# A change to a kernel

A Trainium2 kernel in Tile for eight cores. Each change is traced through the code before it is run; then its result is given, and at the end why.

## The inputs

From the reference program:

~~~python
D_MODEL = 1024
BATCH = 1
SEQ = 512
DEPTH = 1
GRID_W = 64
N_META = 16
NA_HEADS = 8
NA_HEAD_DIM = 64
NA_WIN_ROWS = 8
NA_WIN_COLS = 16
DIFF_HEADS = 4
DIFF_HEAD_DIM = 64
NA_WIDTH = NA_HEADS * NA_HEAD_DIM
DIFF_WIDTH = DIFF_HEADS * 2 * DIFF_HEAD_DIM
N_BRANCH = 2
IN_SPLITS = (NA_WIDTH, NA_WIDTH, NA_WIDTH, DIFF_WIDTH, DIFF_WIDTH, DIFF_WIDTH, D_MODEL, D_MODEL)
IN_COLS = sum(IN_SPLITS)
D_FF = -(-(8 * D_MODEL) // (3 * 256)) * 256
Q_BLOCK = 128
ROPE_THETA = 10000.0
NORM_EPS = 1e-6
SUBLN_EPS = 1e-5
kernel_name = "hybrid_natten_diffattn_gated_block"
_drawn_inputs = setup_float32
def setup_float32(seed: int = 0) -> dict:
    key = jax.random.key(0)
    ks = jax.random.split(key, 20)
    f32 = jnp.float32
    def nrm(k, shape, scale):
        return jax.random.normal(k, shape, f32) * scale
    return {
        "x": nrm(ks[0], (BATCH, SEQ, D_MODEL), 1.0),
        "meta_tokens": nrm(ks[1], (N_META, D_MODEL), 1.0),
        "mix_norm": 1.0 + nrm(ks[2], (DEPTH, D_MODEL), 0.02),
        "w_in": nrm(ks[3], (DEPTH, D_MODEL, IN_COLS), D_MODEL ** -0.5),
        "na_rpb": nrm(ks[4], (DEPTH, NA_HEADS, 2 * NA_WIN_ROWS - 1, 2 * NA_WIN_COLS - 1), 0.1),
        "lambda_q1": nrm(ks[5], (DEPTH, DIFF_HEAD_DIM), 0.1),
        "lambda_k1": nrm(ks[6], (DEPTH, DIFF_HEAD_DIM), 0.1),
        "lambda_q2": nrm(ks[7], (DEPTH, DIFF_HEAD_DIM), 0.1),
        "lambda_k2": nrm(ks[8], (DEPTH, DIFF_HEAD_DIM), 0.1),
        "diff_subln": 1.0 + nrm(ks[9], (DEPTH, 2 * DIFF_HEAD_DIM), 0.02),
        "w_na_out": nrm(ks[10], (DEPTH, NA_WIDTH, D_MODEL), NA_WIDTH ** -0.5),
        "w_diff_out": nrm(ks[11], (DEPTH, DIFF_WIDTH, D_MODEL), DIFF_WIDTH ** -0.5),
        "w_o": nrm(ks[12], (DEPTH, D_MODEL, D_MODEL), D_MODEL ** -0.5),
        "ffn_norm": 1.0 + nrm(ks[13], (DEPTH, D_MODEL), 0.02),
        "w_gate": nrm(ks[14], (DEPTH, D_MODEL, D_FF), D_MODEL ** -0.5),
        "w_up": nrm(ks[15], (DEPTH, D_MODEL, D_FF), D_MODEL ** -0.5),
        "w_down": nrm(ks[16], (DEPTH, D_FF, D_MODEL), D_FF ** -0.5),
        "final_norm": 1.0 + nrm(ks[17], (D_MODEL,), 0.02),
    }
def setup_float32(seed=0):
    import zlib
    import numpy as np
    out = dict(_drawn_inputs(seed))
    spreads = {}
    factors = {'mix_norm': 3.299,
     'na_rpb': 8.0,
     'lambda_q1': 8.0,
     'lambda_k2': 3.286,
     'diff_subln': 5.661,
     'ffn_norm': 3.968,
     'final_norm': 2.868}
    for name, (base, spread) in spreads.items():
        noise = np.random.default_rng([zlib.crc32(name.encode()), seed]).standard_normal(out[name].shape)
        drawn = base * np.exp(spread * noise) if base else spread * noise
        out[name] = __import__('jax').numpy.asarray(drawn.astype(out[name].dtype))
    for name, factor in factors.items():
        out[name] = (out[name] * factor).astype(out[name].dtype)
    return out
def setup_inputs():
    return {k: jnp.asarray(v).astype(jnp.bfloat16) for k, v in setup_float32(0).items()}
~~~

## The kernel

This version passes the check below. Parts that the changes do not touch are left out, as marked.

~~~python
import numpy as np
import ml_dtypes
import concourse.bass as bass
from concourse import mybir
BF = mybir.dt.bfloat16
FH = mybir.dt.float16
F32 = mybir.dt.float32
OP = mybir.AluOpType
AF = mybir.ActivationFunctionType
AX = mybir.AxisListType
COMPUTE = {mybir.EngineType.PE, mybir.EngineType.Activation, mybir.EngineType.DVE, mybir.EngineType.Pool, mybir.EngineType.SP}
GROUPS = [list(range(8))]
ALL = ("core_a", "core_b", "hbm")
PARTS = [(0, 16), (16, 32), (48, 16)]
# ... lines 15 to 23 left out
def _consts():
# ... lines 25 to 33 left out
    ropeq = np.stack([g[:, :, :, e].reshape(128, 512) for e in range(2)], 0).reshape(256, 512)
# ... lines 35 to 38 left out
    ropek = kk.reshape(128, 1056).astype(np.float16)
# ... lines 40 to 42 left out
    for y, (j, b) in enumerate([(0, 0), (1, 8), (3, 32)]):
        qc = 16 * j + qq
        cs = np.clip(qc - 8, 0, 48)
        kc = b + np.arange(32)
        ok = (kc[None, :] >= cs[:, None]) & (kc[None, :] < cs[:, None] + 16)
        m[:, 0, y] = ok
        m[:, 1, y] = np.where(ok, 0.0, -1e30)
    tabb = np.concatenate([eye, eye[::-1], m.reshape(128, 192), np.tile(np.eye(32), (4, 4)), np.tile(np.eye(16), (8, 4))], 1).astype(ml_dtypes.bfloat16)
    return tabh, ropek, ropeq.astype(np.float16), tabb
# ... lines 52 to 60 stand in the diff
    ropeq_d = nc.inline_tensor(ropeq_np, name="ropeq")
    tabb_d = nc.inline_tensor(tabb_np, name="tabb")
    x = ins["x"][0]
    w_in = ins["w_in"][0].rearrange("(k p) c -> p k c", p=128)
    def kp(ap):
        return ap.rearrange("(k p) c -> p k c", p=128)
    with tc.sbuf_pool(name="main", bufs=1) as P, tc.tile_pool(name="scr", bufs=1, space=bass.MemoryType.DRAM) as D:
        hg = [P.tile([128, 4, 8, 64], FH, name=f"hg{h}") for h in range(2)]
        rb = P.tile([128, 8, 64], FH, name="rb")
        rg = [P.tile([128, 8, 64], FH, name=f"rg{i}") for i in range(2)]
        ra = P.tile([128, 8, 64], FH, name="ra")
        xh = [P.tile([128, 8, 8, T], FH, name=f"xh{p}") for p, (o, T) in enumerate(PARTS)]
        r2 = P.tile([128, 8, 64], FH, name="r2")
        yr = [P.tile([128, 8, 8, T], BF, name=f"yr{p}") for p, (o, T) in enumerate(PARTS)]
        oa = [P.tile([4 * T, 8, 256], BF, name=f"oa{p}") for p, (o, T) in enumerate(PARTS)]
# ... lines 76 to 81 left out
        zd = D.tile([16, 64], BF, name="zd")
        tabh = P.tile([128, 256], FH, name="tabh_s")
        ropek = P.tile([128, 2, 528], FH, name="ropek_s")
        ropeq = P.tile([128, 2, 256], FH, name="ropeq_s")
        wn = P.tile([128, 8, 128], BF, name="wn")
        wk = P.tile([128, 8, 128], BF, name="wk")
        wq = P.tile([128, 8, 128], BF, name="wq")
        wv = P.tile([128, 8, 192], BF, name="wv")
        wga = P.tile([128, 8, 256], BF, name="wga")
        bz = P.tile([128, 8, 64], BF, name="bz")
# ... lines 92 to 94 left out
        wo = P.tile([128, 8, 1024], BF, name="wo")
        wg = P.tile([128, 8, 352], BF, name="wg")
        wu = P.tile([128, 8, 352], BF, name="wu")
        wd = P.tile([128, 3, 1024], BF, name="wd")
        hd = (pid // 2) * 128
        xr = x.rearrange("(r c) d -> r c d", r=8)
        nc.gpsimd.memset(z[:], 0.0)
        dum = P.tile([128, 1], F32, name="dum")
        nc.vector.memset(dum[:], 0.0)
# ... lines 104 to 128 stand in the diff
            nc.sync.dma_start(out=gv[8:16], in_=ins["ffn_norm"][0].rearrange("(k p) -> k p", p=128))
            nc.sync.dma_start(out=wga[:], in_=w_in[:, :, bass.ds(pid * 256 + 3072, 256)])
            nc.sync.dma_start(out=xl2[:], in_=x[bass.ds(pid * 64, 64), :])
            nc.sync.dma_start(out=wdf[:], in_=kp(ins["w_diff_out"][0]))
            nc.sync.dma_start(out=wna[:], in_=kp(ins["w_na_out"][0]))
            nc.sync.dma_start(out=wo[:, 0:8:2], in_=kp(ins["w_o"][0])[:, 0:8:2])
        def loads_after_attention():
            for i in (1, 5):
                nc.sync.dma_start(out=wo[:, i:i + 3:2], in_=kp(ins["w_o"][0])[:, i:i + 3:2])
# ... lines 138 to 140 left out
        def loads_after_merge():
            nc.sync.dma_start(out=wd[:, 0:2], in_=kp(ins["w_down"][0][0:256]))
            nc.sync.dma_start(out=wd[0:96, 2], in_=ins["w_down"][0][256:352])
            for T in (16, 32):
                for q in range(4):
                    nc.sync.dma_start(out=grow[T][T * q:T * q + T], in_=ins["final_norm"][256 * q:256 * q + 256].rearrange("(o d) -> o d", o=1).to_broadcast([T, 256]))
# ... lines 147 to 150 left out
        permh = tabh[:, 128:256]
# ... lines 152 to 157 left out
        pn = [P.tile([128, 384], FH, name=f"pn{t}") for t in range(4)]
# ... lines 159 to 161 left out
        for t in range(4):
            nc.gpsimd.memset(pn[t][:, 272:384], 0.0)
# ... lines 164 to 170 left out
        hm = P.tile([128, 8, 16], FH, name="hm")
        qN = P.tile([64, 512], FH, name="qN")
        kN = P.tile([64, 528], FH, name="kN")
        qD = P.tile([128, 256], FH, name="qD")
        kD = P.tile([128, 528], FH, name="kD")
        xT = P.tile([128, 8, 64], BF, name="xT")
        x1 = [P.tile([128, 8, T], BF, name=f"x1{p}") for p, (o, T) in enumerate(PARTS)]
        xg = [P.tile([128, 8, T], FH, name=f"xg{p}") for p, (o, T) in enumerate(PARTS)]
        rall = P.tile([64, 2], F32, name="rall")
        nc.vector.memset(rall[:], 1.0)
        nlam = P.tile([128, 1], F32, name="nlam")
        gall = P.tile([128, 17], F32, name="gall")
        gmix = P.tile([128, 8], FH, name="gmix")
        fold = {T: P.tile([4 * T, 4 * T], F32, name=f"fold{T}") for T in (16, 32)}
        nc.gpsimd.tensor_copy(fold[32][:], tabb[:, 448:576])
        nc.gpsimd.tensor_copy(fold[16][:], tabb[0:64, 576:640])
        shared = [hg[0], hg[1], rb, ra, rg[0], rg[1], r2] + xh + yr + oa
        with tc.collective(replica_groups=GROUPS, sems=16, shared_outs=[t[:] for t in shared]) as cc:
# ... lines 189 to 191 left out
            def gather(i, dst, src, pat="R p f -> S p R f"):
                inc = cc.remote_dma_broadcast_einops(dst, src, remote_sem=cc.sems[i], repeat=pat)
                cc.wait_inc(cc.sems[i], inc, acquire=[dst])
            def a2a(i, dst, src):
                inc = cc.remote_dma_broadcast_einops(flat(dst), flat(src), remote_sem=cc.sems[i], rearrange="R P S F -> S P R F")
                cc.wait_inc(cc.sems[i], inc, acquire=[dst])
            with tc.manual_schedule(engines=COMPUTE), tc.psum_pool(name="ps1", bufs=4) as PS, tc.sbuf_pool(name="w1", bufs=2) as W:
                warm = PS.tile([128, 512], F32, tag="sd", name="warm", bufs=2)
# ... lines 200 to 205 stand in the diff
                nc.vector.tensor_copy(gmix[:], pgm[:])
                dummy(2)
# ... lines 208 to 214 stand in the diff
                    gather(h, hg[h][:], hl[:, sl], "R p k f -> S p k R f")
                junk = W.tile([64, 1024], BF, tag="junk", name="junk")
                nc.scalar.activation(junk[:], xl[:], AF.Square, accum_out=rall[:, 0:1])
                junk2 = W.tile([16, 1024], BF, tag="junk", name="junk2")
                nc.scalar.activation(junk2[:], xm[:], AF.Square, accum_out=rall[0:16, 1:2])
                nc.vector.tensor_scalar(rall[:], rall[:], 1.0 / 1024, 1e-6, OP.mult, OP.add)
                nc.gpsimd.tensor_tensor(rall[:], rall[:], mhalf[0:64], OP.pow)
                dgl = W.tile([64, 80], FH, tag="dg", name="dgl")
                nc.vector.tensor_scalar(dgl[:, 0:64], identh[0:64, 0:64], rall[:, 0:1], None, OP.mult)
                nc.vector.tensor_scalar(dgl[:, 64:80], identh[0:64, 0:16], rall[:, 1:2], None, OP.mult)
                prl = PS.tile([128, 80], F32, tag="mm", name="prl")
                nc.tensor.matmul(prl[:], onesh[0:64, :], dgl[:], start=True, stop=True)
# ... lines 227 to 233 stand in the diff
                for k in range(8):
                    nc.tensor.transpose(tpm[:, k, :], xm[:, 128 * k:128 * k + 128], identb[0:16, 0:16])
                nc.vector.tensor_tensor(hm[:], tpm[:], gmix[:].unsqueeze(2).to_broadcast([128, 8, 16]), OP.mult)
                def hs(k, a=slice(0, 8), c=slice(0, 64)):
                    return hg[k // 4][:, k % 4, a, c]
                def lambdas():
                    lprod = W.tile([128, 2, 64], F32, tag="lp", name="lprod")
                    lsum = W.tile([128, 2], F32, tag="ls", name="lsum")
                    nc.vector.tensor_tensor(lprod[:], lamv[:, 0:2, :], lamv[:, 2:4, :], OP.mult)
                    nc.vector.reduce_sum(lsum[:], lprod[:], axis=AX.X)
                    nc.scalar.activation(lsum[:], lsum[:], AF.Exp)
                    nc.vector.tensor_tensor(nlam[:], lsum[:, 1:2], lsum[:, 0:1], OP.subtract)
# ... lines 246 to 320 stand in the diff
                def small(name):
                    return W.tile([128, 1], F32, tag=name, name=name, bufs=4)
                def na_scores(j):
                    s = PS.tile([128, 272], F32, tag="mm", name="sn")
                    lhs = qN[:, 128 * j:128 * j + 128]
                    nc.tensor.matmul(s[:, 0:256], lhs, kN[:, 64 * BAND[j]:64 * BAND[j] + 256], start=True, stop=False)
                    nc.tensor.matmul(s[:, 0:256], flip, bt[:, KIND[j]].rearrange("p b r c -> p (b r c)"), start=False, stop=True)
                    nc.tensor.matmul(s[:, 256:272], lhs, kN[:, 512:528], start=True, stop=True)
                    st["n", j] = s
                def expo(s, n, p):
                    nm = small("nm")
                    nc.vector.tensor_reduce(nm[:], s[:, 0:n], AX.X, OP.max, negate=True)
                    sm = small("sm")
                    nc.scalar.activation(p[:, 0:n], s[:, 0:n], AF.Exp, bias=nm[:], accum_out=sm[:])
                    return sm
                def na_exp(j):
                    st["ns", j] = expo(st["n", j], 272, pn[j])
                def na_norm(j):
                    sm = st["ns", j]
                    nc.vector.reciprocal(sm[:], sm[:])
                    nc.vector.tensor_scalar(pn[j][:, 0:272], pn[j][:, 0:272], sm[:], None, OP.mult)
                def na_transpose(j):
                    tpp = PS.tile([128, 3, 128], FH, tag="mm", name="tpn")
                    for kb in range(3):
                        nc.tensor.transpose(tpp[:, kb, :], pn[j][:, 128 * kb:128 * kb + 128], identh)
                    (nc.vector.tensor_copy if j % 2 == 0 else nc.scalar.copy)(ptn[:, j], tpp[:])
                def df_scores(t, c):
                    lo = 64 * c
                    s = PS.tile([128, 1024], F32, tag="sd", name="s", bufs=2)
                    qs = qD[lo:lo + 64, 128 * t:128 * t + 128]
                    nc.tensor.matmul(s[:, 0:512], qs, kD[lo:lo + 64, 0:512], start=True, stop=True)
                    nc.tensor.matmul(s[:, 512:528], qs, kD[lo:lo + 64, 512:528], start=True, stop=True)
                    st["d", t, c] = s
                def df_exp(t, c):
                    p = W.tile([128, 528], FH, tag=f"pc{c}", name="pc")
                    st["ds", t, c] = expo(st["d", t, c], 528, p)
                    st["dp", t, c] = p
# ... lines 358 to 365 stand in the diff
                    tpp = PS.tile([128, 5, 128], FH, tag="mm", name="tpd")
                    for kb in range(5):
                        nc.tensor.transpose(tpp[:, kb, :], pa[t][:, 128 * kb:128 * kb + 128], identh)
                    (nc.scalar.copy if t == 0 else nc.vector.tensor_copy)(ptd[:, :, t, :], tpp[:])
                def ht(k, i):
                    return hs(k, slice(i, i + 2)).rearrange("p a b -> p (a b)")
                def v_odd():
                    pvn = PS.tile([128, 3, 64], F32, tag="mm", name="pvn")
                    for i in range(3):
                        for k in range(8):
                            nc.tensor.matmul(pvn[:, i, :], ht(k, 2 * i + 1), wv[:, k, 0:64], start=k == 0, stop=k == 7)
                    for i in range(3):
                        nc.scalar.activation(vn[:, 2 * i + 1, :], pvn[:, i, :], AF.Copy, scale=rc[:, 2 * i + 1:2 * i + 2])
                def v_even(i):
                    pvd = PS.tile([128, 192], F32, tag="mm", name="pvd")
# ... lines 381 to 383 left out
                def v_meta():
                    pvm = PS.tile([16, 192], F32, tag="mm", name="pvm")
                    for k in range(8):
                        nc.tensor.matmul(pvm[:], hm[:, k, :], wv[:, k, :], start=k == 0, stop=k == 7)
                    nc.scalar.activation(vtm[0:16, :], pvm[:], AF.Copy, scale=rc[0:16, 7:8])
                def gate_mm(i, lo=0, hi=8):
                    if lo == 0:
                        st["g", i] = PS.tile([128, 512], F32, tag="mm", name="pg")
                    pg = st["g", i]
                    for k in range(lo, hi):
                        nc.tensor.matmul(pg[:], wga[:, k, 128 * i:128 * i + 128], hs(k), start=k == 0, stop=k == 7)
                def gate_out(i):
                    gt = W.tile([128, 512], F32, tag="gt", name="gt")
                    nc.vector.tensor_tensor(gt[:], st["g", i][:], rbf, OP.mult)
                    for u in range(2):
# ... lines 399 to 465 stand in the diff
                        i = BAND[j] + 2 * kb
                        lhs = vtm[:, 0:64] if kb == 2 else va[:, i // 2, 0:64] if i % 2 == 0 else vn[:, i, :]
                        nc.tensor.matmul(pon[:, 2 * j:2 * j + 2].rearrange("p s c -> p (s c)"), lhs, ptn[:, j, kb, :], start=kb == 0, stop=kb == 2)
                nc.vector.tensor_tensor(ma[:, :, 0:32].rearrange("p s (b c) -> p b s c", c=4), od[:].rearrange("p (b s c) -> p b s c", b=8, c=4),
                                        prb[:].rearrange("p (b s c) -> p b s c", b=8, c=4), OP.mult)
                for u in range(2):
                    (nc.vector.tensor_copy if u == 0 else nc.scalar.copy)(
                        ma[64 * u:64 * u + 64, :, 32:64].rearrange("p s (b c) -> p b s c", c=4), pon[:].rearrange("p b (s c) -> p b s c", c=8)[:, :, :, 4 * u:4 * u + 4])
# ... lines 474 to 478 left out
                gate_mm(1)
# ... lines 480 to 482 left out
                tpx = PS.tile([128, 8, 64], BF, tag="mm", name="tpx")
                for k in range(8):
                    nc.tensor.transpose(tpx[:, k, :], xl2[:, 128 * k:128 * k + 128], identb[0:64, 0:64])
                nc.scalar.copy(xT[:], tpx[:])
            with tc.manual_schedule(engines=COMPUTE), tc.psum_pool(name="ps2", bufs=1, reuse_waits="tile") as PS, tc.sbuf_pool(name="w2", bufs=1) as W:
# ... lines 488 to 491 left out
                pdf = PS.tile([128, 8, 64], F32, name="pdf")
                pna = [PS.tile([128, 4, 64], F32, name=f"pna{g}") for g in range(2)]
# ... lines 494 to 496 left out
                mm = []
                for g in range(2):
# ... lines 499 to 503 left out
                    nc.vector.scalar_tensor_tensor(m2[:], rg[g][:, 4:8], 1.0, pdf[:, g::2], OP.add, OP.mult)
                    m1 = W.tile([128, 4, 64], F32, name=f"m1{g}")
                    nc.vector.scalar_tensor_tensor(m1[:], rg[g][:, 0:4], 1.0, pna[g][:], OP.add, OP.mult)
                    mm.append(W.tile([128, 4, 64], BF, name=f"mm{g}"))
                    nc.vector.tensor_tensor(mm[g][:], m1[:], m2[:], OP.add)
                px = PS.tile([128, 8, 64], F32, name="px")
                for kg in range(2):
                    for d in range(8):
                        for k in range(4):
                            nc.tensor.matmul(px[:, d, :], wo[:, 2 * k + kg, 128 * d:128 * d + 128], mm[kg][:, k, :].rearrange("p (h b c) -> p b h c", h=2, c=4),
                                             start=kg == 0 and k == 0 and d == 0, stop=kg == 1 and k == 3 and d == 7, skip_group_check=True)
                warm = PS.tile([128, 512], F32, name="warm2")
                def dummy(n):
                    for i in range(n):
                        nc.tensor.matmul(warm[:], onesb[:, 0:128], onesb[:], start=True, stop=True)
                dummy(8)
                xsq = W.tile([128, 8, 64], BF, name="xsq")
                for p, (o, T) in enumerate(PARTS):
                    sl = slice(o, o + T)
                    nc.vector.scalar_tensor_tensor(x1[p][:], px[:, :, sl], 0.5, xT[:, :, sl], OP.mult, OP.add)
                    nc.vector.tensor_tensor(xg[p][:], x1[p][:], gall[:, 8:16].unsqueeze(2).to_broadcast([128, 8, T]), OP.mult)
# ... lines 525 to 529 left out
                pr = PS.tile([64, 1], F32, name="pr")
# ... lines 531 to 533 left out
                nc.vector.tensor_scalar(rx[:], pr[:], 1.0 / 1024, 1e-6, OP.mult, OP.add)
                nc.gpsimd.tensor_tensor(rx[:], rx[:], mhalf[0:64, 0:1], OP.pow)
                dummy(4)
                dg3 = W.tile([64, 64], FH, name="dg3")
                nc.vector.tensor_scalar(dg3[:], identh[0:64, 0:64], rx[:], None, OP.mult)
                prx = PS.tile([128, 64], F32, name="prx")
                nc.tensor.matmul(prx[:], onesh[0:64, :], dg3[:], start=True, stop=True)
                rxb = W.tile([128, 64], FH, name="rxb")
                nc.scalar.copy(rxb[:], prx[:])
# ... lines 543 to 545 left out
                dummy(7)
            with tc.psum_pool(name="ps3", bufs=3, reuse_waits="tile") as PS, tc.sbuf_pool(name="w3", bufs=2) as W:
                act, un, red = {}, {}, {}
                def mm(p, f):
                    o, T = PARTS[p]
                    m = 128 if f < 2 else 96
                    if f == 0:
                        act[p] = W.tile([128, 3, 8 * T], BF, tag=f"act{p}", name="act", bufs=1)
                    pgu = PS.tile([128, 2, 8, T], F32, tag="pg", name="pgu")
# ... lines 555 to 558 left out
                def e1(p, f):
                    o, T = PARTS[p]
                    m = 128 if f < 2 else 96
                    rv = r2[:, :, o:o + T]
                    gs = W.tile([128, 8, T], F32, tag="gs", name="gs")
                    nc.vector.tensor_tensor(gs[:m], un[p, f][:m, 0], rv[:m], OP.mult)
                    th = W.tile([128, 8, T], F32, tag="th", name="th")
                    nc.scalar.activation(th[:m], gs[:m], AF.Tanh, scale=0.5)
                    gr = W.tile([128, 8, T], F32, tag="gr", name="gr")
                    nc.gpsimd.tensor_tensor(gr[:m], gs[:m], rv[:m], OP.mult)
                    un[p, f, 1] = th, gr
                def e2(p, f):
                    o, T = PARTS[p]
                    m = 128 if f < 2 else 96
                    th, gr = un[p, f, 1]
                    sg = W.tile([128, 8, T], F32, tag="sg", name="sg")
                    nc.vector.scalar_tensor_tensor(sg[:m], th[:m], 1.0, gr[:m], OP.add, OP.mult)
                    nc.vector.scalar_tensor_tensor(act[p][:m, f, :].rearrange("p (s t) -> p s t", s=8), sg[:m], 0.5, un[p, f][:m, 1], OP.mult, OP.mult)
                def down(p, hook=None):
                    o, T = PARTS[p]
                    ym = W.tile([128, 8, 8, T], BF, tag=f"ym{p}", name="ym", bufs=1)
                    pys = {}
                    steps = [(0, 0), (0, 1), (1, 0), (1, 1), (2, 0), (2, 1), (0, 2), (1, 2), (2, 2), (3, 0), (3, 1), (3, 2)]
                    for d, f in steps:
                        if hook is not None and (d, f) == (0, 2):
                            hook()
                        if f == 0:
                            pys[d] = PS.tile([128, 2, 8 * T], F32, tag="py", name="py")
                        py = pys[d]
                        m = 128 if f < 2 else 96
                        for e in range(2):
                            nc.tensor.matmul(py[:, e], wd[:m, f, 256 * d + 128 * e:256 * d + 128 * e + 128], act[p][:m, f, :],
                                             start=f == 0 and e == 0, stop=f == 2 and e == 1, skip_group_check=True)
                        if f == 2:
                            (nc.vector.tensor_copy if d % 2 == 0 else nc.scalar.copy)(ym[:, :, 2 * d:2 * d + 2, :].rearrange("p s e f -> p e s f"), py[:].rearrange("p e (s f) -> p e s f", s=8))
# ... lines 594 to 600 stand in the diff
                    yb = W.tile([128, 2, 4, T], BF, tag="yb", name="yb")
                    nc.vector.tensor_copy(yb[:], pz[:].rearrange("p (q e) t -> p e q t", e=2))
                    red[p] = yb
# ... lines 604 to 610 stand in the diff
                    ss = W.tile([n, 1], F32, tag="ss", name="ss")
                    nc.scalar.activation(junk[:], pf[:, 0:256], AF.Square, accum_out=ss[:])
                    pg = W.tile([n, 256], F32, tag="pg", name="pg4")
                    nc.vector.tensor_tensor(pg[:], pf[:, 0:256], grow[T][:], OP.mult)
                    red[p] = pf, ss, pg
                def red_c(p):
# ... lines 617 to 625 stand in the diff
                    gather(13 + p, oa[p][:], of[:])
                def store(p):
# ... lines 628 to 634 stand in the diff
                    mm(0, 1)
                    e1(0, 0)
                    mm(0, 2)
                    e1(0, 1)
                    e2(0, 0)
                    mm(1, 0)
                    e1(0, 2)
                    e2(0, 1)
                    e2(0, 2)
                    down(0)
                    e1(1, 0)
                    mm(1, 1)
                    e2(1, 0)
                    e1(1, 1)
                    mm(1, 2)
                    e2(1, 1)
                    e1(1, 2)
                    mm(2, 0)
                    e2(1, 2)
                    e1(2, 0)
                    down(1)
                    e2(2, 0)
                    mm(2, 1)
                    e1(2, 1)
                    red_a(0)
# ... lines 660 to 673 stand in the diff
                    store(2)
~~~

## The check

Each version is built for the chip and then run in the instruction-level simulator with its race detector on. The run must end, and the outputs must be finite and agree with the reference within bounds. A version can fail by a data race, a semaphore race, a deadlock, NaN or inf, wrong values, a read of memory that it has not written, or a refusal by the build. The simulator fills memory that was never written with NaN and refuses most reads of bytes that still belong to an earlier tile. Tile gives a tile its slot at its first write; tiles of one tag take their slots in the order in which the code first writes them, while other ready work may be reordered; a deadlock over slots is found when the kernel is built.

## Change 1, to the kernel above

~~~diff
--- before.py
+++ after.py
@@ -52,9 +52,7 @@
 def kernel(tc, ins, outs):
     nc = tc.nc
     pid = nc.sync.partition_id()
-    ppe = nc.tensor.partition_id()
-    pdv = nc.vector.partition_id()
-    par, ppar, vpar = [r % 2 for r in (pid, ppe, pdv)]
+    par = pid % 2
     tabh_np, ropek_np, ropeq_np, tabb_np = _consts()
     tabh_d = nc.inline_tensor(tabh_np, name="tabh")
     ropek_d = nc.inline_tensor(ropek_np, name="ropek")
@@ -104,25 +102,25 @@
         nc.scalar.activation(dum[:], dum[:], AF.Exp)
         nc.sync.dma_start(out=xl[:], in_=xr[:, bass.ds(pid * 8, 8), :])
         nc.scalar.dma_start(out=tabb[:], in_=tabb_d[:, :])
-        nc.scalar.dma_start(out=ropek[:].rearrange("p a t -> p (a t)"), in_=ropek_d[:, :])
         nc.scalar.dma_start(out=gv[0:8], in_=ins["mix_norm"][0].rearrange("(k p) -> k p", p=128))
         nc.scalar.dma_start(out=xm[:], in_=ins["meta_tokens"][:, :])
         nc.scalar.dma_start(out=tabh[:], in_=tabh_d[:, :])
         nc.gpsimd.dma_start(out=z[0:15, 16:47], in_=ins["na_rpb"][0, 0])
         for i, n in enumerate(["lambda_q1", "lambda_q2", "lambda_k1", "lambda_k2"]):
             nc.gpsimd.dma_start(out=lamv[:, i, :], in_=ins[n][0:1, :].to_broadcast([128, 64]))
+        nc.sync.dma_start(out=wn[:, :, 0:64], in_=w_in[:, :, bass.ds(pid * 64, 64)])
+        nc.sync.dma_start(out=wn[:, :, 64:128], in_=w_in[:, :, bass.ds(pid * 64 + 512, 64)])
+        nc.sync.dma_start(out=zd[:], in_=z[:])
         nc.sync.dma_start(out=wk[:], in_=w_in[:, :, bass.ds(hd + 2048, 128)])
-        nc.sync.dma_start(out=wq[:], in_=w_in[:, :, bass.ds(hd + 1536, 128)])
-        nc.sync.dma_start(out=zd[:], in_=z[:])
+        zap = zd[:]
+        for a in range(2):
+            src = bass.AP(tensor=zap.tensor, offset=zap.offset + 8 * a, ap=[[64, 8], [1, 8], [1, 512]])
+            nc.sync.dma_start(out=bz[64 * a:64 * a + 64].rearrange("p a b -> p (a b)"), in_=src)
         grow = {T: P.tile([4 * T, 256], BF, name=f"grow{T}") for T in (16, 32)}
         def late_loads():
+            nc.sync.dma_start(out=ropek[:].rearrange("p a t -> p (a t)"), in_=ropek_d[:, :])
+            nc.sync.dma_start(out=wq[:], in_=w_in[:, :, bass.ds(hd + 1536, 128)])
             nc.sync.dma_start(out=ropeq[:].rearrange("p a t -> p (a t)"), in_=ropeq_d[bass.ds(par * 128, 128), :])
-            nc.sync.dma_start(out=wn[:, :, 0:64], in_=w_in[:, :, bass.ds(pid * 64, 64)])
-            nc.sync.dma_start(out=wn[:, :, 64:128], in_=w_in[:, :, bass.ds(pid * 64 + 512, 64)])
-            zap = zd[:]
-            for a in range(2):
-                src = bass.AP(tensor=zap.tensor, offset=zap.offset + 8 * a, ap=[[64, 8], [1, 8], [1, 512]])
-                nc.sync.dma_start(out=bz[64 * a:64 * a + 64].rearrange("p a b -> p (a b)"), in_=src)
             nc.sync.dma_start(out=wv[:, :, 64:192], in_=w_in[:, :, bass.ds(hd + 2560, 128)])
             nc.sync.dma_start(out=wv[:, :, 0:64], in_=w_in[:, :, bass.ds(pid * 64 + 1024, 64)])
             nc.sync.dma_start(out=gv[16:17], in_=ins["diff_subln"][0:1, :])
@@ -200,6 +198,8 @@
                 def dummy(n):
                     for i in range(n):
                         nc.tensor.matmul(warm[:], onesb[:, 0:128], onesb[:], start=True, stop=True)
+                ppar = nc.tensor.partition_id() % 2
+                vpar = nc.vector.partition_id() % 2
                 dummy(4)
                 pgm = PS.tile([128, 8], BF, tag="mm", name="pgm")
                 nc.tensor.transpose(pgm[:], gv[0:8, :], identb[0:8, 0:8])
@@ -208,7 +208,7 @@
                 tp = PS.tile([128, 8, 64], BF, tag="mm", name="tp")
                 for k in range(8):
                     nc.tensor.transpose(tp[:, k, :], xl[:, 128 * k:128 * k + 128], identb[0:64, 0:64])
-                dummy(12)
+                dummy(6)
                 for h in range(2):
                     sl = slice(4 * h, 4 * h + 4)
                     nc.vector.tensor_tensor(hl[:, sl], tp[:, sl], gmix[:, sl].unsqueeze(2).to_broadcast([128, 4, 64]), OP.mult)
@@ -227,7 +227,7 @@
                 rl = P.tile([128, 80], FH, name="rl")
                 nc.vector.tensor_copy(rl[:], prl[:])
                 gather(2, rb[:], rl[:, 0:64])
-                nc.vector.tensor_copy(ropeq[0:1, 0, 0:1], rl[0:1, 0:1])
+                nc.vector.tensor_copy(ropek[0:1, 0, 0:1], rl[0:1, 0:1])
                 late_loads()
                 rm = rl[:, 64:80]
                 tpm = PS.tile([128, 8, 16], BF, tag="mm", name="tpm")
@@ -246,75 +246,73 @@
                     nc.vector.tensor_scalar(nlam[:], nlam[:], -0.2, None, OP.add)
                 lambdas()
                 bt = P.tile([128, 3, 4, 8, 8], BF, name="bt")
-                for y in range(3):
+                def bias(y, eng):
                     o = [16, 8, 0][y]
                     bv = bt[:, y].rearrange("p b r c -> p r b c")
                     mv = [mask[:, i, y].rearrange("p (b c) -> p b c", b=4).unsqueeze(1).to_broadcast([128, 8, 4, 8]) for i in range(2)]
-                    nc.gpsimd.tensor_tensor(bv, bz[:, :, o:o + 32].rearrange("p r (b c) -> p r b c", b=4), mv[0], OP.mult)
-                    nc.gpsimd.tensor_tensor(bv, bv, mv[1], OP.add)
+                    eng.tensor_tensor(bv, bz[:, :, o:o + 32].rearrange("p r (b c) -> p r b c", b=4), mv[0], OP.mult)
+                    eng.tensor_tensor(bv, bv, mv[1], OP.add)
+                pe = PS.tile([128, 512], F32, tag="mm", name="pe")
+                pmn = PS.tile([128, 32], F32, tag="mm", name="pmn")
                 pk = PS.tile([128, 512], F32, tag="mm", name="pk")
-                pmk = PS.tile([128, 16], F32, tag="mm", name="pmk")
-                pcol = PS.tile([128, 8], F32, tag="mm", name="pcol")
-                pq = PS.tile([128, 256], F32, tag="mm", name="pq")
+                pcol = PS.tile([128, 8], F32, tag="sd", name="pcol", bufs=2)
                 for k in range(4):
-                    nc.tensor.matmul(pk[:], wk[:, k, :], hs(k), start=k == 0, stop=False)
-                def q_proj(lo, hi):
-                    for k in range(lo, hi):
-                        nc.tensor.matmul(pq[:], wq[:, k, :], hg[k // 4][:, k % 4].rearrange("p b (r c) -> p (b r) c", c=8)[:, :, bass.ds(ppar * 4, 4)], start=k == 0, stop=k == 7)
+                    nc.tensor.matmul(pe[:], wn[:, k, :], hs(k), start=k == 0, stop=False)
                 for k in range(8):
-                    nc.tensor.matmul(pmk[:], wk[:, k, :], hm[:, k, :], start=k == 0, stop=k == 7)
-                q_proj(0, 4)
+                    nc.tensor.matmul(pmn[:, 0:16], wn[:, k, :], hm[:, k, :], start=k == 0, stop=k == 7)
                 for k in range(4, 8):
-                    nc.tensor.matmul(pk[:], wk[:, k, :], hs(k), start=False, stop=k == 7)
-                q_proj(4, 8)
-                c16 = W.tile([128, 528], FH, tag="c16", name="c16")
-                nc.scalar.copy(c16[:, 512:528], pmk[:])
-                nc.scalar.copy(c16[:, 0:512], pk[:])
+                    nc.tensor.matmul(pe[:], wn[:, k, :], hs(k), start=False, stop=k == 7)
+                for k in range(8):
+                    nc.tensor.matmul(pk[:], wk[:, k, :], hs(k), start=k == 0, stop=k == 7)
+                for k in range(8):
+                    nc.tensor.matmul(pmn[:, 16:32], wk[:, k, :], hm[:, k, :], start=k == 0, stop=k == 7)
                 rbf = rb[:].rearrange("p r c -> p (r c)")
-                rrk = W.tile([128, 2, 528], FH, tag="rrk", name="rrk")
-                nc.vector.tensor_tensor(rrk[:, :, 512:528], ropek[:, :, 512:528], rm.unsqueeze(1).to_broadcast([128, 2, 16]), OP.mult)
-                nc.vector.tensor_tensor(rrk[:, :, 0:512], ropek[:, :, 0:512], rbf.unsqueeze(1).to_broadcast([128, 2, 512]), OP.mult)
-                rrq = W.tile([128, 2, 256], FH, tag="rrq", name="rrq")
-                for a in range(2):
-                    nc.vector.tensor_tensor(rrq[:, a].rearrange("p (g c) -> p g c", c=4), ropeq[:, a].rearrange("p (g c) -> p g c", c=4),
-                                            rb[:].rearrange("p b (r c) -> p (b r) c", c=8)[:, :, bass.ds(vpar * 4, 4)], OP.mult)
                 e0 = identh[:, 0:1]
                 for i in range(7):
                     nc.tensor.matmul(pcol[:, i:i + 1], rb[:, i:i + 2, :].rearrange("p a b -> p (a b)"), e0, start=True, stop=True)
                 nc.tensor.matmul(pcol[0:16, 7:8], rm, e0, start=True, stop=True)
-                pd = PS.tile([128, 1024], F32, tag="sd", name="pd", bufs=2)
-                nc.tensor.matmul(pd[:, 0:512], permh, c16[:, 0:512], start=True, stop=True)
-                nc.tensor.matmul(pd[:, 512:528], permh, c16[:, 512:528], start=True, stop=True)
-                t1 = W.tile([128, 528], FH, tag="t1", name="t1")
-                t2 = W.tile([128, 528], FH, tag="t2", name="t2")
-                nc.vector.tensor_tensor(t1[:], c16[:], rrk[:, 0, :], OP.mult)
-                nc.vector.tensor_tensor(t2[:], pd[:, 0:528], rrk[:, 1, :], OP.mult)
-                nc.vector.tensor_tensor(kD[:], t1[:], t2[:], OP.add)
-                c16q = W.tile([128, 256], FH, tag="c16q", name="c16q")
-                nc.scalar.copy(c16q[:], pq[:])
+                bias(1, nc.gpsimd)
+                bias(2, nc.gpsimd)
+                nc.vector.scalar_tensor_tensor(qN[:], pe[0:64], 0.125, rbf[0:64], OP.mult, OP.mult)
+                nc.vector.tensor_tensor(kN[:, 0:512], pe[64:128], rbf[64:128], OP.mult)
+                nc.vector.tensor_tensor(kN[:, 512:528], pmn[64:128, 0:16], rm[64:128], OP.mult)
+                bias(0, nc.vector)
                 rc = W.tile([128, 8], F32, tag="rc", name="rc")
                 nc.scalar.copy(rc[:, 0:7], pcol[:, 0:7])
                 nc.scalar.copy(rc[0:16, 7:8], pcol[0:16, 7:8])
-                pdq = PS.tile([128, 1024], F32, tag="sd", name="pdq", bufs=2)
-                nc.tensor.matmul(pdq[:, 0:256], permh, c16q[:], start=True, stop=True)
+                c16 = W.tile([128, 528], FH, tag="c16", name="c16")
+                nc.scalar.copy(c16[:, 0:512], pk[:])
+                nc.scalar.copy(c16[:, 512:528], pmn[:, 16:32])
+                rrk = W.tile([128, 2, 528], FH, tag="rrk", name="rrk")
+                rrq = W.tile([128, 2, 256], FH, tag="rrq", name="rrq")
+                c16q = W.tile([128, 256], FH, tag="c16q", name="c16q")
+                t1 = W.tile([128, 528], FH, tag="t1", name="t1")
+                t2 = W.tile([128, 528], FH, tag="t2", name="t2")
                 t1q = W.tile([128, 256], FH, tag="t1q", name="t1q")
                 t2q = W.tile([128, 256], FH, tag="t2q", name="t2q")
-                nc.vector.tensor_tensor(t1q[:], c16q[:], rrq[:, 0, :], OP.mult)
-                nc.vector.tensor_tensor(t2q[:], pdq[:, 0:256], rrq[:, 1, :], OP.mult)
-                nc.vector.tensor_tensor(qD[:], t1q[:], t2q[:], OP.add)
-                pe = PS.tile([128, 512], F32, tag="mm", name="pe")
-                pmn = PS.tile([128, 16], F32, tag="mm", name="pmn")
-                def na_proj(lo, hi):
-                    for k in range(lo, hi):
-                        nc.tensor.matmul(pe[:], wn[:, k, :], hs(k), start=k == 0, stop=k == 7)
-                    if hi == 8:
-                        for k in range(8):
-                            nc.tensor.matmul(pmn[:], wn[:, k, :], hm[:, k, :], start=k == 0, stop=k == 7)
-                def na_q():
-                    nc.vector.scalar_tensor_tensor(qN[:], pe[0:64], 0.125, rbf[0:64], OP.mult, OP.mult)
-                def na_k():
-                    nc.vector.tensor_tensor(kN[:, 0:512], pe[64:128], rbf[64:128], OP.mult)
-                    nc.vector.tensor_tensor(kN[:, 512:528], pmn[64:128], rm[64:128], OP.mult)
+                def k_rope():
+                    nc.vector.tensor_tensor(rrk[:, :, 512:528], ropek[:, :, 512:528], rm.unsqueeze(1).to_broadcast([128, 2, 16]), OP.mult)
+                    nc.vector.tensor_tensor(rrk[:, :, 0:512], ropek[:, :, 0:512], rbf.unsqueeze(1).to_broadcast([128, 2, 512]), OP.mult)
+                    pd = PS.tile([128, 1024], F32, tag="sd", name="pd", bufs=2)
+                    nc.tensor.matmul(pd[:, 0:512], permh, c16[:, 0:512], start=True, stop=True)
+                    nc.tensor.matmul(pd[:, 512:528], permh, c16[:, 512:528], start=True, stop=True)
+                    nc.vector.tensor_tensor(t1[:], c16[:], rrk[:, 0, :], OP.mult)
+                    nc.vector.tensor_tensor(t2[:], pd[:, 0:528], rrk[:, 1, :], OP.mult)
+                    nc.vector.tensor_tensor(kD[:], t1[:], t2[:], OP.add)
+                def q_proj():
+                    pq = PS.tile([128, 256], F32, tag="mm", name="pq")
+                    for k in range(8):
+                        nc.tensor.matmul(pq[:], wq[:, k, :], hg[k // 4][:, k % 4].rearrange("p b (r c) -> p (b r) c", c=8)[:, :, bass.ds(ppar * 4, 4)], start=k == 0, stop=k == 7)
+                    nc.scalar.copy(c16q[:], pq[:])
+                def q_rope():
+                    pdq = PS.tile([128, 1024], F32, tag="sd", name="pdq", bufs=2)
+                    nc.tensor.matmul(pdq[:, 0:256], permh, c16q[:], start=True, stop=True)
+                    for a in range(2):
+                        nc.vector.tensor_tensor(rrq[:, a].rearrange("p (g c) -> p g c", c=4), ropeq[:, a].rearrange("p (g c) -> p g c", c=4),
+                                                rb[:].rearrange("p b (r c) -> p (b r) c", c=8)[:, :, bass.ds(vpar * 4, 4)], OP.mult)
+                    nc.vector.tensor_tensor(t1q[:], c16q[:], rrq[:, 0, :], OP.mult)
+                    nc.vector.tensor_tensor(t2q[:], pdq[:, 0:256], rrq[:, 1, :], OP.mult)
+                    nc.vector.tensor_tensor(qD[:], t1q[:], t2q[:], OP.add)
                 ptn = P.tile([128, 4, 3, 128], FH, name="ptn")
                 ptd = P.tile([128, 5, 2, 128], FH, name="ptd")
                 st = {}
@@ -358,8 +356,8 @@
                 def df_norm(t):
                     s0, s1 = st["ds", t, 0], st["ds", t, 1]
                     nc.vector.reciprocal(s0[:], s0[:])
+                    nc.vector.reciprocal(s1[:], s1[:])
                     nc.vector.tensor_scalar(st["dp", t, 0][:], st["dp", t, 0][:], s0[:], None, OP.mult)
-                    nc.vector.reciprocal(s1[:], s1[:])
                     nc.vector.tensor_tensor(s1[:], s1[:], nlam[:], OP.mult)
                     nc.vector.scalar_tensor_tensor(pa[t][:, 0:528], st["dp", t, 1][:], s1[:], st["dp", t, 0][:], OP.mult, OP.add)
                 def df_transpose(t):
@@ -399,67 +397,66 @@
                         nc.scalar.activation(mg[i][:, :, 32 * u:32 * u + 32].rearrange("p s (b c) -> p b s c", c=4),
                                              gt[:].rearrange("p (b s c) -> p b s c", b=8, c=8)[:, :, :, 4 * u:4 * u + 4], AF.Tanh, scale=0.5)
                     a2a(4 + i, rg[i][:], mg[i][:])
-                na_proj(0, 4)
+                na_scores(0)
+                na_exp(0)
+                na_scores(1)
+                na_exp(1)
+                na_scores(2)
+                k_rope()
+                na_exp(2)
+                na_norm(0)
+                q_proj()
+                na_transpose(0)
+                na_norm(1)
+                na_scores(3)
+                q_rope()
+                na_exp(3)
+                na_transpose(1)
                 df_scores(0, 0)
                 df_scores(0, 1)
-                na_proj(4, 8)
                 df_exp(0, 0)
                 df_exp(0, 1)
-                na_q()
+                na_norm(2)
                 df_scores(1, 0)
                 v_even(0)
                 df_exp(1, 0)
                 df_scores(1, 1)
+                na_transpose(2)
+                na_norm(3)
                 df_norm(0)
                 v_even(1)
                 df_exp(1, 1)
-                na_k()
+                na_transpose(3)
                 df_transpose(0)
-                na_scores(0)
                 v_even(2)
                 df_norm(1)
-                na_exp(0)
-                na_scores(1)
                 v_even(3)
-                na_exp(1)
-                df_transpose(1)
                 v_meta()
-                na_scores(2)
-                na_norm(0)
-                na_exp(2)
-                na_transpose(0)
                 pgs = PS.tile([128, 17], BF, tag="mm", name="pgs")
                 nc.tensor.transpose(pgs[:], gv[:], identb[0:17, 0:17])
                 nc.scalar.copy(gall[:], pgs[:])
+                df_transpose(1)
                 po = PS.tile([128, 256], F32, tag="mm", name="po")
                 for kb in range(5):
                     nc.tensor.matmul(po[:], va[:, kb, 64:192] if kb < 4 else vtm[:, 64:192], ptd[:, kb].rearrange("p t q -> p (t q)"), start=kb == 0, stop=kb == 4)
                 osq = W.tile([128, 256], BF, tag="osq", name="osq")
                 nc.scalar.activation(osq[:], po[:], AF.Square)
-                na_norm(1)
-                na_scores(3)
-                na_transpose(1)
+                v_odd()
                 pss = PS.tile([128, 2], F32, tag="sd", name="pss", bufs=2)
                 for i in range(2):
                     nc.tensor.matmul(pss[:, i:i + 1], osq[:, 128 * i:128 * i + 128], onesb[:, 0:1], start=True, stop=True)
                 rs = W.tile([128, 2], F32, tag="rs", name="rs")
                 nc.vector.tensor_scalar(rs[:], pss[:], 1.0 / 128, 1e-5, OP.mult, OP.add)
                 nc.gpsimd.tensor_tensor(rs[:], rs[:], mhalf[:], OP.pow)
-                na_exp(3)
                 od = W.tile([128, 256], F32, tag="od", name="od")
                 nc.vector.tensor_scalar(od[:], po[:], gall[:, 16:17], 0.8, OP.mult, OP.mult)
-                na_norm(2)
-                v_odd()
-                na_transpose(2)
-                gate_mm(0, 0, 4)
+                gate_mm(0, 0, 5)
                 dg2 = W.tile([128, 2, 128], FH, tag="dg2", name="dg2")
                 for i in range(2):
                     nc.vector.tensor_scalar(dg2[:, i, :], identh, rs[:, i:i + 1], None, OP.mult)
                 prb = PS.tile([128, 256], F32, tag="sd", name="prb", bufs=2)
                 nc.tensor.matmul(prb[:], onesh[:], dg2[:].rearrange("p a b -> p (a b)"), start=True, stop=True)
-                na_norm(3)
-                na_transpose(3)
-                gate_mm(0, 4, 8)
+                gate_mm(0, 5, 8)
                 pon = PS.tile([64, 8, 64], F32, tag="mm", name="pon")
                 for j in range(4):
                     for kb in range(3):
@@ -594,7 +591,7 @@
                     a2a(10 + p, yr[p][:], ym[:])
                 def red_a(p):
                     o, T = PARTS[p]
-                    pz = PS.tile([128, 8, T], F32, tag="py", name="pz")
+                    pz = PS.tile([128, 8, T], F32, tag="pg", name="pz")
                     nc.tensor.matmul(pz[:], identb, x1[p][:], start=True, stop=False)
                     for s in range(8):
                         nc.tensor.matmul(pz[:], identb, yr[p][:, s], start=False, stop=s == 7)
@@ -604,7 +601,7 @@
                 def red_b(p):
                     o, T = PARTS[p]
                     n, yb = 4 * T, red[p]
-                    pf = PS.tile([n, 257], F32, tag="pf", name="pf", bufs=2)
+                    pf = PS.tile([n, 256], F32, tag="pf", name="pf", bufs=1)
                     for e in range(2):
                         nc.tensor.matmul(pf[:, 128 * e:128 * e + 128], yb[:, e].rearrange("p q t -> p (q t)"), identb, start=True, stop=True)
                     junk = W.tile([n, 256], BF, tag="junk", name="junk3")
@@ -617,9 +614,10 @@
                     o, T = PARTS[p]
                     n = 4 * T
                     pf, ss, pg = red[p]
-                    nc.tensor.matmul(pf[:, 256:257], fold[T][0:n, 0:n], ss[:], start=True, stop=True)
+                    pfs = PS.tile([n, 1], F32, tag="pfs", name="pfs", bufs=1)
+                    nc.tensor.matmul(pfs[:], fold[T][0:n, 0:n], ss[:], start=True, stop=True)
                     ro = W.tile([n, 1], F32, tag="ro", name="ro")
-                    nc.vector.tensor_scalar(ro[:], pf[:, 256:257], 1.0 / 1024, 1e-6, OP.mult, OP.add)
+                    nc.vector.tensor_scalar(ro[:], pfs[:], 1.0 / 1024, 1e-6, OP.mult, OP.add)
                     nc.gpsimd.tensor_tensor(ro[:], ro[:], mhalf[0:n, 0:1], OP.pow)
                     of = W.tile([n, 256], BF, tag="of", name="of")
                     nc.vector.tensor_scalar(of[:], pg[:], ro[:], None, OP.mult)
@@ -628,7 +626,7 @@
                     o, T = PARTS[p]
                     ov = outs[0][0].rearrange("(r h) (q d) -> q h r d", r=8, q=4)
                     for q in range(4):
-                        eng = nc.sync if q % 2 == 0 or p < 2 else nc.scalar
+                        eng = nc.sync if q % 2 == 0 or p < 1 else nc.scalar
                         eng.dma_start(out=ov[q, o:o + T], in_=oa[p][T * q:T * q + T])
                 with tc.manual_schedule(engines=COMPUTE):
                     mm(0, 0)
@@ -660,14 +658,13 @@
                     mm(2, 2)
                     e2(2, 1)
                     e1(2, 2)
+                    e2(2, 2)
                     red_b(0)
-                    e2(2, 2)
-                    down(2, lambda: red_c(0))
+                    down(2, lambda: (red_c(0), red_a(1)))
                     store(0)
-                    red_a(1)
                     red_b(1)
+                    red_a(2)
                     red_c(1)
-                    red_a(2)
                     red_b(2)
                     red_c(2)
                     store(1)
~~~

### Trace

1. Hunks in diff order.
 - Top of `kernel`: `par = pid % 2`; the tensor and vector ids leave.
 - Loads: `ropek` and `wq` move to `late_loads`; `wn`, `zd`, `bz` move early.
 - `ppar`, `vpar` are read after `def dummy`; `dummy(12)` becomes 6.
 - The gating copy writes `ropek` instead of `ropeq`.
 - Projections: `bias(y, eng)`; `pe`, `pmn` [128,32], `pk` in tag mm; `pcol` in tag sd; `k_rope`, `q_rope` become functions, and `q_proj` loses its arguments.
 - `df_norm`: the second reciprocal moves up.
 - Attention schedule: NA scores first, `df_transpose(1)` and `v_odd` moved, gate split 5/3.
 - `red_a`: `pz` to tag pg. `red_b`/`red_c`: `pf` one buffer, new `pfs`. `store`: odd quarters of p=1 go to the scalar queue. Tail order and hook change.

2. Ids. `par` is used by the `ropeq` load on sync, and comes from the sync id as before. `ppar` feeds a PE access pattern in `q_proj`, `vpar` a DVE one in `q_rope`; both names are bound in code before those functions run. Whether an id read is accepted inside the manual schedule depends on the builder; nothing printed speaks against it, and the engine matches each use.

3. Early loads. Could `bz` read `zd` too soon? `zd[:]` is written from `z`, which gets its memset and the `na_rpb` DMA earlier in code. The Trainium skill's DMA page says that one queue does not order two DMAs, so a completion wait is needed. Writer and reader are the same instructions as before on the same DRAM tensor (`tensor=zap.tensor`), and Tile derives dependencies from tensor accesses. In the old place nothing else forced completion of `zd` either: the only gate was on `rl`. Largest element: 8 + 7·64 + 7 + 511 = 974, below 1024. Closed.

4. Late loads. `nc.vector.tensor_copy(ropek[0:1, 0, 0:1], rl[0:1, 0:1])` writes one fp16 element. Does that value survive? The DMA of all of `ropek` follows in `late_loads()`, a write after write, and `k_rope` reads after both. `wq` is written there before `q_proj`; `ropeq` before `q_rope`, now without the stray element. All land in tiles of pool P of their own.

5. Projection accumulation. `pe` gets k=0..3 (start at 0), then `pmn[:, 0:16]` runs k=0..7 in another bank, then `pe` k=4..7 with stop at 7. The second `pmn` group, columns 16:32, begins with a start that clears the bank's bits. Does it harm columns 0:16? That group had ended, and clearing touches bits and not data, as the skill's PSUM page has it. The readers `pmn[64:128, 0:16]` and `pmn[:, 16:32]` match the writers. DVE reading while PE writes the same bank: both groups precede the readers in code, and Tile orders a bank by tile.

6. Operands. `bias(0, nc.vector)` uses SBUF inputs starting at partition 0 and three free dimensions, as many as the `ma` tensor_tensor with its `p b s c` views. `scalar_tensor_tensor(qN[:], pe[0:64], 0.125, rbf[0:64], ...)` has one PSUM input. Pool receives only SBUF tiles. All three kinds of `bt` are written before `na_scores(0)`, so hidden `KIND` does not matter.

7. Tag mm, four slots, by first write from `pe`: pe 1, pmn 2, pk 3, sn0 4, sn1 5, sn2 6, pq 7, tpn0 8, sn3 9, tpn1 10, pvd0 11, tpn2 12, pvd1 13, tpn3 14, tpd0 15, pvd2 16, pvd3 17, pvm 18, pgs 19, tpd1 20, po 21, pvn 22, pg0 23, pon 24. It is enough for each n that all tiles up to n−4 are finished.
 - sn1 relies on `pe`: read by `qN` and `kN` earlier. sn2 relies on `pmn`: read by `kN` and the `c16` copy earlier. pq relies on `pk`: copied to `c16` earlier.
 - tpn0 relies on sn0: `na_exp(0)` earlier. sn3 relies on sn1: `na_exp(1)`. tpn1 relies on sn2: `na_exp(2)`. pvd0 relies on pq: copied inside `q_proj`. pvd1 relies on sn3: `na_exp(3)` earlier.
 - pgs 19 relies on tpd0, copied in `df_transpose(0)`. po 21 relies on pvd3, pg0 23 on pgs, pon 24 on tpd1: evacuated earlier; the `v_even` evacuation lines are hidden and untouched.
 Every dependence points backwards in code.

8. Tag sd, two slots: warm, pcol, pd, pdq, s00, s01, s10, s11, pss, prb. pd needs warm, whose last printed use is `dummy(6)`. pdq needs `pcol`: read by the two `rc` copies before `k_rope`. s00 needs pd (read by `t2`), s01 needs pdq (read by `t2q`), s10 needs `df_exp(0, 0)`, s11 `df_exp(0, 1)`, pss `df_exp(1, 0)`, prb `df_exp(1, 1)`. All precede.

9. `sm` and `nm`, four slots: n0, n1, n2, n3, d00, d01, d10, d11. An `sm` is held until its normalisation. d00 needs `na_norm(0)`, d01 `na_norm(1)`, d10 `na_norm(2)`: all earlier. Is d11 safe? It needs `na_norm(3)`, and the order is `na_norm(3)`, `df_norm(0)`, `v_even(1)`, `df_exp(1, 1)`. Safe. `pc0`, `pc1` have two tiles each for two slots.

10. Data order in attention. `na_norm(j)` precedes `na_transpose(j)` for 0..3. `df_norm(1)` precedes `df_transpose(1)`, which precedes `po`; `v_meta` precedes `po`; `pgs` to `gall` precedes `od`; `v_odd` and `na_transpose(3)` precede `pon`. In `df_norm`, the reciprocal of `s1` only moves ahead of an operation on `s0`. Gate: k=0..4 start, 5..7 stop, same tile through `st["g", 0]`.

11. Cross-engine cycle? ACT does the `rc` and `c16` copies before the exponentials; their PE producers precede `na_scores(0)`. DVE in `k_rope` waits for `ropek`, issued on sync after the gating copy, which DVE performs much earlier. Pool's `bias(1)` waits for `bz`, issued before the manual region. No cycle.

12. Third PSUM pool. pg 3 banks (2·8·32·4 = 2048 bytes), py 3, pf 1, pfs 1: eight. Are pg slots free for `pz`? Lines 555–558 may keep `un` in PSUM, so take the worst case, release at `e2`. Order: 00, 01, 02, 10, 11, 12, 20, 21, pz0, 22, pz1, pz2. pz0 needs 12: `e2(1, 2)` is before `down(1)`. 22 needs 20: `e2(2, 0)` earlier. For pz1 it is enough that all up to 21 are finished: `e2(2, 1)` earlier. For pz2 it is enough that all up to pz0 are finished: copied to `yb` earlier. Tag py: in `down`, d=3 needs d=0, evacuated at step (0,2).

13. `pf` with one buffer: `red_c` still unpacks `pf` but no longer reads it, so its last readers are the square and the `grow` product in `red_b`. pf1 and pf2 follow them. `pfs` is read by `ro` in the same `red_c`. `fold[T]` times `ss` has the same operands. `yb2` comes after `red_b(0)`, and `ss2`, `pg2` after `red_c(0)`.

14. Hook: `red_c(0)` follows `red_b(0)`; `red_a(1)` waits on `yr[1]`, sent by every core in `down(1)`, before any core enters `down(2)`. So no core waits for something behind its own wait. `red_b(1)`, `red_a(2)`, `red_c(1)` keep keys separate by p. `red_a(2)` follows `a2a(12)`.

15. `store(1)` on scalar reads `oa[1]` after `gather(14)` with `acquire=[dst]`; `store(2)` already splits between two queues the same way. The scalar work for outputs is all before it in code.

16. Weighing. No fault was found. The riskiest new access is `pz` in the pg slots beside live `pgu` tiles, closed by `e2(1, 2)` and `e2(2, 1)` preceding; next the id reads inside the manual region, which rest on the builder. The forecast is a pass.

Verdict before the run: it passes the check (chance of passing: 86 in 100).

### Result

The version passed the check.

## Why change 1 passed

A near version deadlocked:

~~~text
concourse.bass_interp.DeadlockException: Deadlock detected!
Tile pz_1259 (needed by I-1260, InstMatmult from kernel.py::591) is waiting for a slot of tag 'py' of pool 'ps3' (bufs=3); all of that tag's slots are held by py_1235, py_1240, py_1245.
If the tiles on a line above must be live at the same time, raise bufs= for their tag or give some of them another tag.
Core 0, ins I-1261, InstMatmult from kernel.py::593 deadlocked waiting for instruction I-1260, InstMatmult from kernel.py::591 to start in instruction I-1261
Core 0, ins I-1262, InstMatmult from kernel.py::593 deadlocked waiting for instruction I-1261, InstMatmult from kernel.py::593 to start in instruction I-1262
[cut]
~~~

From that version to this one:

~~~diff
--- before.py
+++ after.py
@@ -335,5 +335,7 @@
                     st["ns", j] = expo(st["n", j], 272, pn[j])
                 def na_norm(j):
-                    nc.vector.tensor_scalar(pn[j][:, 0:272], pn[j][:, 0:272], st["ns", j][:], None, OP.divide)
+                    sm = st["ns", j]
+                    nc.vector.reciprocal(sm[:], sm[:])
+                    nc.vector.tensor_scalar(pn[j][:, 0:272], pn[j][:, 0:272], sm[:], None, OP.mult)
                 def na_transpose(j):
                     tpp = PS.tile([128, 3, 128], FH, tag="mm", name="tpn")
@@ -354,6 +356,8 @@
                 def df_norm(t):
                     s0, s1 = st["ds", t, 0], st["ds", t, 1]
-                    nc.vector.tensor_tensor(s1[:], nlam[:], s1[:], OP.divide)
-                    nc.vector.tensor_scalar(st["dp", t, 0][:], st["dp", t, 0][:], s0[:], None, OP.divide)
+                    nc.vector.reciprocal(s0[:], s0[:])
+                    nc.vector.reciprocal(s1[:], s1[:])
+                    nc.vector.tensor_scalar(st["dp", t, 0][:], st["dp", t, 0][:], s0[:], None, OP.mult)
+                    nc.vector.tensor_tensor(s1[:], s1[:], nlam[:], OP.mult)
                     nc.vector.scalar_tensor_tensor(pa[t][:, 0:528], st["dp", t, 1][:], s1[:], st["dp", t, 0][:], OP.mult, OP.add)
                 def df_transpose(t):
@@ -588,5 +592,5 @@
                 def red_a(p):
                     o, T = PARTS[p]
-                    pz = PS.tile([128, 8, T], F32, tag="py", name="pz")
+                    pz = PS.tile([128, 8, T], F32, tag="pg", name="pz")
                     nc.tensor.matmul(pz[:], identb, x1[p][:], start=True, stop=False)
                     for s in range(8):
~~~

The easiest place to break was `red_a(1)`, now called from the hook `lambda: (red_c(0), red_a(1))` in the middle of `down(2)`. At step (0,2) `pys` already holds the three `py` tiles of d=0, 1 and 2, none of them evacuated, because the copies to `ym` run only when `f == 2`. With `bufs=3` that tag is full. The line that keeps this right is `pz = PS.tile([128, 8, T], F32, tag="pg", name="pz")`: `pz` takes a slot from `pg` instead. There, even if a `pgu` tile is held until its `e2`, a slot is free for this `pz`: the copy of the first `pz` to `yb` in `red_a(0)` and `e2(2, 1)` both stand before `down(2)`.

The near version differs here by `tag="py"`. Its message says that the tile `pz` waits for a slot of tag `py` of pool `ps3`, all held by three `py` tiles. Those three are released only by matmuls and copies after the hook, while the hook's `pz` is to be written before them, so the wait cannot end. In the original kernel `red_a(1)` came after `down(2)`, so `tag="py"` did no harm there. The hunks that swap `OP.divide` for reciprocal and multiply touch no slot of `ps3`.

On a chip. No chip run of this version is shown, and a pass in the simulator leaves that open.

The trace in hindsight. The forecast was right. Step 12 decided it: its `pg` sequence gives the hook's `pz` a released slot. It counted `py` only within `down`, and neither it nor step 14 said that three `py` tiles are live at the hook, so the reason for the tag change was left unstated.

Step 7's mm order holds: 19−4=15 makes `tpd0` the tile that `pgs` relies on there, and pvd3 at 17 is the one that `po` at 21 relies on.

Step 14's "before any core enters `down(2)`" is true only core by core. Each core sends in its own `down(1)` before its own `down(2)`, but nothing printed holds one core out of `down(2)` until another has sent; the step's conclusion needs only the order within each core.

The pass settles the doubt of step 2 about id reads inside the manual region. Steps 7, 8 and 12 leaned on left-out lines: the `v_even` evacuation, possible later `dummy` calls and the `pgu` evacuation.

To carry over. When a call is moved into a hook inside a loop under `tc.manual_schedule`, count the tiles of its pool tag that are live at that point and released only after the hook; the new tile needs a slot beyond them or another tag.
